# A change to a kernel

A Trainium2 kernel in Tile for eight cores. Each change is traced through the code before it is run; then its result is given, and at the end why.

## The inputs

From the reference program:

~~~python
D_MODEL = 1024
BATCH = 1
SEQ = 256
DEPTH = 2
GRID_W = 64
CTX_LEN = 256
RMS_EPS = 1e-6
ROPE_BASE = 10000.0
FNET_GROUPS = 4
FNET_GROUP_DIM = 64
FNET_WIDTH = FNET_GROUPS * FNET_GROUP_DIM
NA_HEADS = 12
NA_HEAD_DIM = 64
NA_WIDTH = NA_HEADS * NA_HEAD_DIM
NA_KH = 8
NA_KW = 16
NA_KEYW = 2 * NA_KW
NA_NCB = GRID_W // NA_KW
AB_IN = FNET_WIDTH + 3 * NA_WIDTH
AB_OUT = FNET_WIDTH + NA_WIDTH
RET_HEADS = 4
RET_DK = D_MODEL // RET_HEADS
RET_DV = 2 * RET_DK
RET_QK = RET_HEADS * RET_DK
RET_V = RET_HEADS * RET_DV
RET_IN = 2 * RET_QK + 2 * RET_V
RET_CHUNK = 128
N_EXPERTS = 16
N_GROUPS = 4
EXPERTS_PER_GROUP = N_EXPERTS // N_GROUPS
TOP_K = 2
D_EXPERT = D_MODEL // 2
kernel_name = 'hybrid_fnet_natten_retnet_moe_dit'
_drawn_inputs = setup_float32
def setup_float32(seed: int = 0) -> dict:
    key = jax.random.key(0)
    ks = jax.random.split(key, 20)
    n_even = (DEPTH + 1) // 2
    n_odd = DEPTH // 2
    def nrm(k, shape, scale):
        return jax.random.normal(k, shape, jnp.float32) * scale
    base_decay = -(5.0 + jnp.arange(RET_HEADS, dtype=jnp.float32)) * math.log(2.0)
    return {
        'x': nrm(ks[0], (BATCH, SEQ, D_MODEL), 1.0),
        'c': nrm(ks[1], (BATCH, D_MODEL), 1.0),
        'ctx': nrm(ks[2], (BATCH, CTX_LEN, D_MODEL), 1.0),
        'c_ctx': nrm(ks[3], (D_MODEL,), 1.0),
        'ada_w': nrm(ks[4], (DEPTH, D_MODEL, 6 * D_MODEL), 0.5 * D_MODEL ** -0.5),
        'ada_b': nrm(ks[5], (DEPTH, 6 * D_MODEL), 0.02),
        'norm_g': 1.0 + nrm(ks[6], (DEPTH, 2, D_MODEL), 0.02),
        'final_norm_g': 1.0 + nrm(ks[7], (D_MODEL,), 0.02),
        'mixab_w_in': nrm(ks[8], (n_even, D_MODEL, AB_IN), D_MODEL ** -0.5),
        'mixab_w_out': nrm(ks[9], (n_even, AB_OUT, D_MODEL), AB_OUT ** -0.5),
        'na_rpb': nrm(ks[10], (n_even, NA_HEADS, 2 * NA_KH - 1, 2 * NA_KW - 1), 0.1),
        'ret_w_in': nrm(ks[11], (n_odd, D_MODEL, RET_IN), D_MODEL ** -0.5),
        'ret_w_out': nrm(ks[12], (n_odd, RET_V, D_MODEL), RET_V ** -0.5),
        'ret_decay': base_decay[None, None, :] + nrm(ks[13], (n_odd, 2, RET_HEADS), 0.05),
        'router_w': nrm(ks[14], (D_MODEL, N_EXPERTS), D_MODEL ** -0.5),
        'router_b': nrm(ks[15], (N_EXPERTS,), 0.01),
        'moe_w1': nrm(ks[16], (DEPTH, N_EXPERTS, D_MODEL, D_EXPERT), D_MODEL ** -0.5),
        'moe_w3': nrm(ks[17], (DEPTH, N_EXPERTS, D_MODEL, D_EXPERT), D_MODEL ** -0.5),
        'moe_w2': nrm(ks[18], (DEPTH, N_EXPERTS, D_EXPERT, D_MODEL), D_EXPERT ** -0.5),
    }
def setup_float32(seed=0):
    import zlib
    import numpy as np
    out = dict(_drawn_inputs(seed))
    spreads = {}
    factors = {'final_norm_g': 2.863, 'na_rpb': 8.0}
    for name, (base, spread) in spreads.items():
        noise = np.random.default_rng([zlib.crc32(name.encode()), seed]).standard_normal(out[name].shape)
        drawn = base * np.exp(spread * noise) if base else spread * noise
        out[name] = __import__('jax').numpy.asarray(drawn.astype(out[name].dtype))
    for name, factor in factors.items():
        out[name] = (out[name] * factor).astype(out[name].dtype)
    return out
def setup_inputs():
    return {k: jnp.asarray(v).astype(jnp.bfloat16) for k, v in setup_float32(0).items()}
~~~

## The kernel

This version passes the check below. Parts that the changes do not touch are left out, as marked.

~~~python
import contextlib
import ml_dtypes
import numpy as np
import concourse.bass as bass
from concourse import mybir
BF = mybir.dt.bfloat16
F32 = mybir.dt.float32
I32 = mybir.dt.int32
ALU = mybir.AluOpType
AF = mybir.ActivationFunctionType
AX = mybir.AxisListType
GROUPS = [list(range(8))]
EPS = 1e-6
NK = 8
def input_shard_spec():
    e = ("core_a", "core_b", "hbm")
    return {
        "moe_w1": (None, e, None, None),
        "moe_w3": (None, e, None, None),
        "moe_w2": (None, e, None, None),
    }
def _bf(a):
    return np.ascontiguousarray(a.astype(np.float32)).astype(ml_dtypes.bfloat16)
def _consts():
# ... lines 25 to 31 left out
    iota1 = np.tile(np.arange(1, 129)[None, :], (128, 1))
# ... lines 33 to 65 left out
def kernel(tc, ins, outs):
# ... lines 67 to 76 left out
    with contextlib.ExitStack() as stack:
        W = stack.enter_context(tc.sbuf_pool(name="w", bufs=1))
        C = stack.enter_context(tc.sbuf_pool(name="c", bufs=1))
        PM = stack.enter_context(tc.psum_pool(name="pm", bufs=4))
        PT = stack.enter_context(tc.psum_pool(name="pt", bufs=2))
        PS = stack.enter_context(tc.psum_pool(name="ps", bufs=2))
        phase = [None]
        def new_phase(nm):
            if phase[0] is not None:
                phase[0].close()
            phase[0] = contextlib.ExitStack()
            a = phase[0].enter_context(tc.sbuf_pool(name=nm, bufs=1, reuse_waits="tile"))
            b = phase[0].enter_context(tc.sbuf_pool(name=nm + "2", bufs=2, reuse_waits="tile"))
            return a, b
        S, S2 = new_phase("pa")
        def mmp(shape=(128, 512)):
            return PM.tile(list(shape), F32, name="mm", tag="mm")
        def smp(shape):
            return PS.tile(list(shape), F32, name="sm", tag="sm")
        def trp(shape):
            return PT.tile(list(shape), BF, name="tr", tag="tr")
        def collect(pairs, outs_, inc=16):
            with tc.collective(replica_groups=GROUPS, shared_outs=[o[:] for o in outs_], sems=1) as cc:
                (recv,) = cc.sems
                tot = 0
                for o, i, kw in pairs:
                    tot += cc.remote_dma_broadcast_einops(o, i, remote_sem=recv, **kw)
                cc.wait_inc(recv, tot, acquire=[o[:] for o in outs_])
        def bc(ap, shape):
            return ap.to_broadcast(shape)
        def after(dst, src, sync_=True):
            cls = mybir.DependencyClass.Sync if sync_ else mybir.DependencyClass.NoSync
            tc.add_manual_dep(dst.ins, src.ins.name, mybir.DependencyInfo(cls, mybir.DependencyReason.DATA), reason="pace")
        pid_v = dve.partition_id()
        pending = []
        def pump(n, src=None):
            for _ in range(min(n, len(pending))):
                d = pending.pop(0)()
                if src is not None:
                    after(d, src)
        wz = C.tile([128, 512], BF, name="wz")
        pool_e.memset(wz[:], 0.0)
        inv1024 = C.tile([128, 128], BF, name="inv1024")
        pool_e.memset(inv1024[:], 1.0 / 1024)
        def keep_warm(n, src=None):
            d = mmp()
            for _ in range(n):
                i = pe.matmul(d[:], wz[:, 0:128], wz[:], start=True, stop=True)
                if src is not None:
                    after(i, src, False)
        def split(w):
            return w.rearrange("(k p) c -> p k c", p=128)
        crow = S.tile([16, 128], BF, name="crow")
        sync.dma_start(out=crow[0:8, :], in_=ins["c"][0].rearrange("(a b) -> a b", b=128))
        act.dma_start(out=crow[8:16, :], in_=ins["c_ctx"][:].rearrange("(a b) -> a b", b=128))
        ident = C.tile([128, 128], BF, name="ident")
        sync.dma_start(out=ident[:], in_=ident_d[:, :])
        xin = S.tile([128, 4, 1024], BF, name="xin")
# ... lines 135 to 137 left out
        ada0a = W.tile([128, 8, 256], BF, name="ada0a")
        sync.dma_start(out=ada0a[:], in_=split(adaw[0, :, bass.ds(pid * 256, 256)]))
        adb0a = S.tile([1, 256], BF, name="adb0a")
        sync.dma_start(out=adb0a[:], in_=adab[0:1, bass.ds(pid * 256, 256)])
        sync.dma_start(out=xin[:, 2:4], in_=ins["ctx"][0].rearrange("(t p) d -> p t d", p=128))
        grow = S.tile([40, 128], BF, name="grow")
        sync.dma_start(out=grow[0:32, :], in_=ins["norm_g"].rearrange("l j (a b) -> (l j a) b", b=128))
        sync.dma_start(out=grow[32:40, :], in_=ins["final_norm_g"][:].rearrange("(a b) -> a b", b=128))
        dec = C.tile([128, 2], BF, name="dec")
        sync.dma_start(out=dec[:], in_=bass.AP(ins["ret_decay"], pid // 2, [[0, 128], [4, 2]]))
        win = ins["mixab_w_in"][0]
        wab = S.tile([128, 8, 512], BF, name="wab")
        def wcol(dst, off, n=64):
            return sync.dma_start(out=wab[:, :, dst:dst + n], in_=split(win[:, bass.ds(off, n)]))
        pa, pb = pid * 64, (pid // 2) * 64 + 512
# ... lines 153 to 157 left out
        corf = C.tile([128, 36], F32, name="corf")
        pending.append(lambda: sync.dma_start(out=corf[:], in_=cf_d[bass.ds(pid, 1)].rearrange("o p c -> (o p) c")))
        corb = C.tile([128, 64], BF, name="corb")
        pending.append(lambda: sync.dma_start(out=corb[:], in_=cs_d[bass.ds(pid, 1)].rearrange("o p c -> (o p) c")))
        hsel, hsel8 = corf[:, 0:2], corf[:, 2:4]
        xown = S.tile([64, 1024], BF, name="xown")
        pending.append(lambda: sync.dma_start(out=xown[0:32, :], in_=ins["x"][0, bass.ds(pid * 32, 32), :]))
        pending.append(lambda: sync.dma_start(out=xown[32:64, :], in_=ins["ctx"][0, bass.ds(pid * 32, 32), :]))
        cb = C.tile([128, 1920], BF, name="cb")
# ... lines 167 to 172 left out
        hA = S.tile([128, 2, 256], BF, name="hA")
        hB = S.tile([128, 256], BF, name="hB")
        def hank(dst, off):
            src = bass.AP(rpb, off, [[1, 64], [31, 4], [1, 64]])
            return sync.dma_start(out=dst.rearrange("p (a b) -> p a b", a=4), in_=src)
# ... lines 178 to 182 left out
        ada0b = W.tile([128, 8, 512], BF, name="ada0b")
        adb0b = C.tile([1, 512], BF, name="adb0b")
        a0b = split(adaw[0, :, bass.ds(pid * 512 + 2048, 512)])
        wout = ins["mixab_w_out"][0]
        wo = W.tile([128, 10, 1024], BF, name="wo")
        wob = wo[64:128, 0:8, :].rearrange("p (a b) c -> p a b c", b=2)
        rwb = C.tile([128, 8, 16], BF, name="rwb")
        rbb = C.tile([64, 16], BF, name="rbb")
        base = C.tile([128, 256], F32, name="base")
# ... lines 192 to 205 left out
        def expert(l, j):
            tl = {}
            for key, kk in (("moe_w1", 8), ("moe_w3", 8), ("moe_w2", 4)):
                v = split(ins[key][l, j])
                h = kk // 2
                def ld(first, key=key, kk=kk, v=v, h=h):
                    if first:
                        tl[key] = W.tile([128, kk, 4096 // kk], BF, name="%s_%d%d" % (key, l, j), tag="%s_%d" % (key, j))
                        return sync.dma_start(out=tl[key][:, 0:h], in_=v[:, 0:h])
                    return sync.dma_start(out=tl[key][:, h:], in_=v[:, h:])
# ... lines 216 to 218 left out
        def experts_of(l):
            at = len(pending)
            ex = [expert(l, j) for j in range(2)]
            e = pending[at:]
            pending[at:] = e[0:4] + e[6:10] + e[4:6] + e[10:12]
            return ex
        ex0 = experts_of(0)
        adb1 = C.tile([1, 768], BF, name="adb1")
        ada1 = {}
        def ld_ada1(i):
            ada1[i] = W.tile([128, 8, 256 + 256 * i], BF, name="ada1%d" % i, tag="ada0%s" % "ab"[i])
            return sync.dma_start(out=ada1[i][:], in_=split(adaw[1, :, bass.ds(pid * 768 + 256 * i, 256 + 256 * i)]))
# ... lines 231 to 236 left out
        wr = W.tile([128, 8, 1024], BF, name="wr")
        for i, off in enumerate(((pid // 2) * 256, (pid // 2) * 256 + 1024, pid * 256 + 2048, pid * 256 + 4096)):
            pending.append(lambda i=i, off=off: sync.dma_start(out=wr[:, :, 256 * i:256 * i + 256], in_=split(rw[:, bass.ds(off, 256)])))
        crope = C.tile([128, 4, 2, 256], BF, name="crope")
# ... lines 241 to 243 left out
        def ld_wo2(i):
            if i % 4 == 0:
                wo2[i // 4] = W.tile([128, 8, 1024], BF, name="wo2%d" % i, tag="wo2a" if i == 0 else "wo")
            q = i % 4
            return sync.dma_start(out=wo2[i // 4][:, 2 * q:2 * q + 2], in_=rwo[:, 2 * i:2 * i + 2])
        for i in range(8):
            pending.append(lambda i=i: ld_wo2(i))
        ex1 = experts_of(1)
        keep_warm(4)
        warm = C.tile([128, 2], F32, name="warm")
        dve.memset(warm[:], 1.0)
        def preload(func, src=None):
            i = act.activation(warm[0:1, 1:2], warm[0:1, 0:1], func)
            if src is not None:
                after(i, src, False)
            return i
        def ln_exp_set(src=None):
            i = act.preload_act_table_set("natural_log_exp_and_others")
            if src is not None:
                after(i, src, False)
        ln_exp_set()
        epsc = C.tile([128, 1], F32, name="epsc")
# ... lines 266 to 268 left out
        th = S.tile([128, 16], F32, name="th")
        th_i = act.activation(th[:], rt[:], AF.Exp, scale=-1.0)
        ex = C.tile([128, 2], F32, name="dex")
        after(act.activation(ex[:], dec[:], AF.Exp), th_i, False)
        lgm = C.tile([128, 2], F32, name="lgm")
        ln_i = act.activation(lgm[:], ex[:], AF.Ln, scale=-1.0, bias=1.0)
        nlb = C.tile([128, 1], F32, name="nlb")
        dve.tensor_scalar(nlb[:], lgm[:, 1:2], -1.0, None, op0=ALU.mult)
        scd = S.tile([128, 16], F32, name="scd")
        dve.tensor_scalar(scd[:], th[:], 1e30, 1.0, op0=ALU.min, op1=ALU.add)
        scr = S.tile([128, 16], F32, name="scr")
        dve.reciprocal(scr[:], scd[:])
        sc = C.tile([128, 8, 2], BF, name="sc")
# ... lines 282 to 285 left out
        vec = C.tile([128, 40], F32, name="vec")
        dve.tensor_copy(vec[:], grt[:])
        one2 = C.tile([1, 2], BF, name="one2")
# ... lines 289 to 291 left out
        def ada_part(wt, bt, n, nm):
            return ada_finish(ada_matmul(wt, bt, n, nm), n, nm)
        def ada_matmul(wt, bt, n, nm):
            ps = smp([128, n, 2])
            for t in range(n):
                for k in range(NK):
                    mi = pe.matmul(ps[:, t, :], wt(t, k), sc[:, k, :], start=(k == 0), stop=False)
                    if nm == "mc" and k == 0:
                        after(mi, box["tr"], False)
                ai = pe.matmul(ps[:, t, :], bt[0:1, t * 128:(t + 1) * 128], one2[:], start=False, stop=True)
            if nm == "mc":
                keep_warm(4, ai)
            return ps
        def ada_finish(ps, n, nm, src=None):
            my = C.tile([128, n, 2], F32, name=nm + "m")
            ada_ready.append(dve.tensor_copy(my[:], ps[:]))
            if src is not None:
                after(ada_ready[-1], src, False)
            al = C.tile([128, 8, n, 2], F32, name=nm + "a")
            collect([(al[:], my[:], dict(repeat="R p t v -> S p R t v"))], [al])
            return al[:].rearrange("p r t v -> p (r t) v")
        def scaled(gi, scv, nm):
            o = C.tile([128, 8, 2], F32, name=nm)
            dve.scalar_tensor_tensor(o[:], in0=scv, scalar=1.0, in1=bc(gv[:, gi, :].unsqueeze(2), [128, 8, 2]), op0=ALU.add, op1=ALU.mult)
            return o
        modA = ada_part(lambda t, k: ada0a[:, k, t * 128:(t + 1) * 128], adb0a, 2, "ma")
        pump(n_first, ada_ready[0])
        def rsqrt(ms_ap, p, n, nm):
            l_ = C.tile([p, n], F32, name=nm + "l", tag="rl%d_%d" % (p, n))
            act.activation(l_[:], ms_ap, AF.Ln, bias=epsc[0:p, :])
            r_ = C.tile([p, n], F32, name=nm + "r", tag="rr%d_%d" % (p, n))
            return r_, act.activation(r_[:], l_[:], AF.Exp, scale=-0.5)
        ss = S.tile([128, 4], F32, name="ss")
        xn = S.tile([128, 4, 1024], BF, name="xn")
# ... lines 326 to 334 left out
        xm = S.tile([128, 8, 512], BF, name="xm")
        for k in range(NK):
            tp = trp([128, 512]) if k % 2 else PM.tile([128, 512], BF, name="xtp", tag="mm")
# ... lines 338 to 352 left out
        qA = S.tile([64, 512], BF, name="qA")
        act.activation(qA[:], q_ps[0:64, :], AF.Copy, scale=0.125)
        qB = S.tile([128, 2, 128], BF, name="qB")
        qb4 = q_ps[64:128, :].rearrange("p (v h t) -> p v h t", v=2, h=2)
        qbt = S.tile([128, 2, 128], F32, name="qbt")
        act.activation(qbt[64:128], qb4[:, :, 0, :], AF.Copy, scale=hsel8[64:128, 0:1])
        dve.scalar_tensor_tensor(qB[64:128], in0=qb4[:, :, 1, :], scalar=hsel8[64:128, 1:2], in1=qbt[64:128], op0=ALU.mult, op1=ALU.add)
        kAB = S.tile([128, 512], BF, name="kAB")
# ... lines 361 to 365 left out
        vAB = S.tile([128, 4, 128], BF, name="vAB")
        pump(3, dve.tensor_copy(vAB[:], v_ps[:]))
        hmA = S.tile([128, 2, 256], BF, name="hmA")
        hmB = S.tile([128, 256], BF, name="hmB")
# ... lines 370 to 372 left out
        ob = S.tile([128, 8, 2, 32], BF, name="ob")
        def att_a(i, qap, kp, hm, lat, npump):
# ... lines 375 to 378 left out
            if lat:
                pe.matmul(s_ps[:, 0:256], flip, hm, start=False, stop=True)
            nm = S.tile([128, 1], F32, name="nm%d" % i)
            dve.tensor_reduce(nm[:], s_ps[:, 0:n], axis=AX.X, op=ALU.max, negate=True)
            pr = S.tile([128, 512], BF, name="pr%d" % i)
            sm = S.tile([128, 1], F32, name="sms%d" % i)
            ei = act.activation(pr[:, 0:n], s_ps[:, 0:n], AF.Exp, bias=nm[:], accum_out=sm[:])
            pump(npump, ei)
            ri = S.tile([128, 1], F32, name="ri%d" % i)
            dve.reciprocal(ri[:], sm[:])
            dg = S.tile([128, 128], BF, name="dg%d" % i)
            dve.tensor_scalar(dg[:], ident[:], ri[:], None, op0=ALU.mult)
            return pr, dg, ei
        def att_b(i, pr, dg, lat, vcol, writes):
            kk = range(4) if lat else range(2, 4)
            m = len(kk)
            pt_ps = PT.tile([128, 4, 128], F32, name="ptp", tag="tr")
            for c in range(m):
                pe.matmul(pt_ps[:, c, :], pr[:, c * 128:(c + 1) * 128], dg[:], start=True, stop=True)
            pt = S.tile([128, 4, 128], BF, name="pt%d" % i, tag="pt%d" % (i % 3))
# ... lines 399 to 405 left out
        def wA(t, v):
            def f(oo):
                dve.tensor_copy(ob[0:64, 4 * t:4 * t + 4, v, :], oo.rearrange("p (s t) -> p s t", t=32))
            return f
        def wB(v):
            def f(oo):
                src = oo.rearrange("p (s t) -> p s t", t=32)
                dve.tensor_scalar(ob[64:128, 0:4, v, :], src, hsel[64:128, 0:1], None, op0=ALU.mult)
                dve.tensor_scalar(ob[64:128, 4:8, v, :], src, hsel[64:128, 1:2], None, op0=ALU.mult)
            return f
        heads = [(qA[:, 0:128], kAB[0:64], hmA[:, 0, :], True, 0), (qA[:, 128:256], kAB[0:64], hmA[:, 1, :], True, 0),
                 (qB[64:128, 0, :], kAB[64:128], hmB[:], True, 0), (qA[:, 256:384], kAB[0:64], None, False, 0),
                 (qA[:, 384:512], kAB[0:64], None, False, 0), (qB[64:128, 1, :], kAB[64:128], None, False, 0)]
        fin = [(0, wA(0, 0)), (0, wA(1, 0)), (64, wB(0)), (0, wA(0, 1)), (0, wA(1, 1)), (64, wB(1))]
        st = {}
        for i in range(9):
            if i < 6:
                st[i] = att_a(i, *heads[i])
            if i == 4:
# ... lines 425 to 427 left out
                fa = S.tile([128, 512], BF, name="fa")
# ... lines 429 to 431 left out
            if i == 6:
# ... lines 433 to 435 left out
                z = S.tile([128, 4, 2, 2, 16], BF, name="z")
# ... lines 437 to 446 left out
        fy = S.tile([32, 8, 2, 32], BF, name="fy")
        act.activation(fy[:].rearrange("p s v t -> p v s t"), fo_ps[:].rearrange("p v (s t) -> p v s t", t=32), AF.Copy, scale=1.0 / 128)
        A2 = scaled(1, modB[:, 16:24, :], "A2")
        def merged(ap3, v):
            return ap3.rearrange("p k v -> p (k v)") if v == 2 else ap3[:, :, 0]
        def dense(ap3, v, nm):
            o = C.tile([128, 8 * v], F32, name=nm)
            dve.tensor_copy(o[:].rearrange("p (k v) -> p k v", v=v), ap3[:, :, 0:v])
            return o[:]
        rw32 = C.tile([128, 8, 16], F32, name="rw32")
        after(dve.tensor_copy(rw32[:], rwb[:]), ada_ready[1], False)
        ident32 = C.tile([128, 128], F32, name="ident32")
        after(dve.tensor_copy(ident32[:], ident[:]), ada_ready[1], False)
        rb32 = C.tile([64, 16], F32, name="rb32")
        after(dve.tensor_copy(rb32[:], rbb[:]), ada_ready[1], False)
        def prep_route(l, v, A, B):
            n = 32 * v
            kv = lambda ap: ap.rearrange("p k (v t) -> p (k v) t", v=v)
            bx = C.tile([128, 8, n], F32, name="bx%d" % l, tag="bx")
            dve.tensor_copy(kv(bx[:]), bc(B.unsqueeze(2), [128, 8 * v, 32]))
            bxb = C.tile([128, 8, n], BF, name="bxb%d" % l, tag="bxb")
            bxb_i = dve.tensor_copy(bxb[:], bx[:])
            if l == 0:
                pidt = C.tile([128, 2], F32, name="pidt")
                after(dve.tensor_copy(pidt[:], vec[:, bass.ds(pid_v * 2, 2)]), bxb_i, False)
            rwa = C.tile([128, v, 8, 16], F32, name="rwa%d" % l, tag="rwa")
            A3_ = A.rearrange("p (k v) -> p k v", v=v)
            for i in range(v):
                dve.tensor_tensor(rwa[:, i], rw32[:], bc(A3_[:, :, i:i + 1], [128, 8, 16]), op=ALU.mult)
            brow = C.tile([n, 1024], F32, name="brow%d" % l, tag="brow")
            for h in range(2):
                b_ps = mmp([n, 512])
                for k in range(4):
                    pe.matmul(b_ps[:, k * 128:(k + 1) * 128], bxb[:, 4 * h + k, :], ident[:], start=True, stop=True)
                act.copy(brow[:, h * 512:(h + 1) * 512], b_ps[:])
            br_ps = mmp([n, 16])
            for k in range(NK):
                pe.matmul(br_ps[:], bx[:, k, :], rw32[:, k, :], start=(k == 0), stop=(k == NK - 1))
            br16 = C.tile([n, 16], F32, name="br16%d" % l, tag="br16")
            act.copy(br16[:], br_ps[:])
            return br16, brow, rwa, bxb_i
        prep0 = prep_route(0, 2, merged(A2[:], 2), dense(modB[:, 8:16, :], 2, "b2"))
        keep_warm(2, fo_i)
        hT = C.tile([128, 8, 2, 32], F32, name="hT")
        ot = trp([128, 8, 64])
        for k in range(NK):
            ot_i = pe.transpose(ot[:, k, :], xown[:, k * 128:(k + 1) * 128], ident[0:64, 0:64])
            after(ot_i, lastmm, False)
        after(dve.tensor_copy(hT[:].rearrange("p k v t -> p k (v t)"), ot[:]), prep0[3], False)
        obr = C.tile([128, 8, 64], BF, name="obr")
        fyr = C.tile([128, 2, 64], BF, name="fyr")
# ... lines 498 to 500 left out
        S, S2 = new_phase("pb")
        D = C.tile([128, 4, 256], BF, name="D")
        def decay_table(t, src):
            up = S2.tile([128, 256], F32, name="dup")
            un = S2.tile([128, 256], F32, name="dun")
            after(dve.tensor_scalar(up[:], base[:], -128.0 * t, 0.0, op0=ALU.add, op1=ALU.max), src, False)
            after(dve.tensor_scalar(un[:], base[:], -128.0 * t, 0.0, op0=ALU.add, op1=ALU.min), src, False)
            dve.tensor_scalar(up[:], up[:], lgm[:, 0:1], None, op0=ALU.mult)
            dve.scalar_tensor_tensor(up[:], in0=un[:], scalar=nlb[:], in1=up[:], op0=ALU.mult, op1=ALU.add)
            act.activation(D[:, t, :], up[:], AF.Exp)
            blk = D[:, t, 128 * t:128 * t + 128]
            dve.scalar_tensor_tensor(blk, in0=ident[:], scalar=1.0, in1=blk, op0=ALU.add, op1=ALU.mult)
            bi = S2.tile([128, 2], F32, name="dbi")
            dve.tensor_scalar(bi[:, 0:1], lgm[:, 0:1], 256.0 - 128.0 * t, None, op0=ALU.mult)
            dve.tensor_scalar(bi[:, 1:2], lgm[:, 1:2], 256.0 + 128.0 * t, None, op0=ALU.mult)
            ef = S2.tile([128, 256], F32, name="def", tag="dup")
            eb = S2.tile([128, 256], F32, name="deb", tag="dun")
            act.activation(ef[:], base[:], AF.Exp, scale=lgm[:, 0:1], bias=bi[:, 0:1])
            act.activation(eb[:], base[:], AF.Exp, scale=nlb[:], bias=bi[:, 1:2])
            dve.tensor_tensor(D[:, 2 + t, :], ef[:], eb[:], op=ALU.add)
        def kvx(ap, v):
            return ap.rearrange("p k (v t) -> p (k v) t", v=v)
        def gated(src, A, v, nm, dt):
            res = []
            for q in range(2):
                kvs = slice(4 * q * v, (4 * q + 4) * v)
                sq = S.tile([128, 4, 32 * v], BF, name="gq%s%d" % (nm, q))
                act.activation(sq[:], src[q][:], AF.Square)
                ha = S.tile([128, 4, 32 * v], dt, name="ga%s%d" % (nm, q))
                last = dve.tensor_tensor(kvx(ha[:], v), kvx(src[q][:], v), bc(A[:, kvs].unsqueeze(2), [128, 4 * v, 32]), op=ALU.mult)
                res.append((sq, ha))
            return res, last
        def mix_route(l, v, lhs, rhs_list, h_in, g, A, prepped, np_):
            n, nt = 32 * v, 2 * v
            nkk = len(rhs_list)
            T = lambda nm, *sh: S.tile([n] + list(sh), F32, name=nm + str(l))
            kv = lambda ap: ap.rearrange("p k (v t) -> p (k v) t", v=v)
            br16, brow, rwa, _ = prepped
            tick = S.tile([1, 2], BF, name="tick%d" % l)
            pump(np_, dve.tensor_copy(tick[:], rhs_list[0][0:1, 0:2]))
            yh = []
            for h in range(2):
# ... lines 543 to 548 left out
            hn = C.tile([128, 8, n], F32, name="hn%d" % l)
            ss_ps = mmp([n, 1])
            lg_ps = [mmp([n, 16]) for i in range(v)]
            xts = []
            for h in range(2):
                ks = slice(4 * h, 4 * h + 4)
                kvs = slice(4 * h * v, (4 * h + 4) * v)
                t_ = S.tile([128, 4, n], F32, name="gt%d%d" % (l, h), tag="pgt%d" % h)
                dve.tensor_tensor(kv(t_[:]), kv(yh[h][:]), bc(g[:, kvs].unsqueeze(2), [128, 4 * v, 32]), op=ALU.mult)
                dve.tensor_tensor(hn[:, ks], t_[:], h_in[:, ks], op=ALU.add)
                sq = S.tile([128, 4, n], BF, name="sqr%d%d" % (l, h))
                act.activation(sq[:], hn[:, ks], AF.Square)
                hab = S.tile([128, 4, n], BF, name="hab%d%d" % (l, h))
                dve.tensor_tensor(kv(hab[:]), kv(hn[:, ks]), bc(A[:, kvs].unsqueeze(2), [128, 4 * v, 32]), op=ALU.mult)
                xt_ps = trp([n, 512])
                for k in range(4):
# ... lines 565 to 569 left out
                for k in range(4):
                    tr_i = pe.transpose(xt_ps[:, k * 128:(k + 1) * 128], hab[:, k, :], ident[:])
                xts.append(xt_ps)
            keep_warm(5 if v == 2 else 18, tr_i)
            r, _ = rsqrt(ss_ps[:], n, 1, "rst")
            lgs = T("lgs", 16)
            for i in range(v):
                pr_ = slice(32 * i, 32 * i + 32)
                dve.scalar_tensor_tensor(lgs[pr_, :], in0=lg_ps[i][pr_, :], scalar=r[pr_, :], in1=br16[pr_, :], op0=ALU.mult, op1=ALU.add)
            e = T("e", 16)
            preload(AF.Tanh, act.activation(e[:], lgs[:], AF.Exp, scale=-1.0))
            xs = [S.tile([n, 512], BF, name="xs%d%d" % (l, h)) for h in range(2)]
            def evac_x(h):
                return dve.scalar_tensor_tensor(xs[h][:], in0=xts[h][:], scalar=r[:], in1=brow[:, h * 512:(h + 1) * 512], op0=ALU.mult, op1=ALU.add)
            evac_x(0)
            e1 = T("e1", 16)
            dve.tensor_scalar(e1[:], e[:], 1e30, 1.0, op0=ALU.min, op1=ALU.add)
            s = T("s", 16)
            dve.reciprocal(s[:], e1[:])
            b = T("b", 4, 4)
            dve.tensor_tensor(b[:].rearrange("p g e -> p (g e)"), s[:], rb32[0:n, :], op=ALU.add)
            pr = T("prs", 4, 6)
            dve.tensor_tensor(pr[:, :, 0:3], b[:, :, 0:3], b[:, :, 1:4], op=ALU.add)
            dve.tensor_tensor(pr[:, :, 3:5], b[:, :, 0:2], b[:, :, 2:4], op=ALU.add)
            dve.tensor_tensor(pr[:, :, 5:6], b[:, :, 0:1], b[:, :, 3:4], op=ALU.add)
            gs = T("gs", 4)
            dve.tensor_reduce(gs[:], pr[:], axis=AX.X, op=ALU.max)
# ... lines 597 to 600 left out
            mb = T("mbb", 4, 4)
            dve.tensor_tensor(mb[:], b[:], bc(pen[:].unsqueeze(2), [n, 4, 4]), op=ALU.add)
            t8 = T("t8", 8)
            mbf = mb[:].rearrange("p g e -> p (g e)")
            dve.max(t8[:], mbf)
            gate = T("gate", 17)
            gate_i = dve.scalar_tensor_tensor(gate[:, 0:16], in0=mbf, scalar=t8[:, 1:2], in1=s[:], op0=ALU.is_ge, op1=ALU.mult, accum_out=gate[:, 16:17])
            after(evac_x(1), gate_i, False)
            xall = [S.tile([128, nt, 512], BF, name="xall%d%d" % (l, h)) for h in range(2)]
            gall = S.tile([128, nt, 17], F32, name="gall%d" % l)
            with tc.collective(replica_groups=GROUPS, shared_outs=[xall[0][:], xall[1][:], gall[:]], sems=3) as cc:
                parts = [(xall[0], xs[0]), (gall, gate), (xall[1], xs[1])]
                incs = [cc.remote_dma_broadcast_einops(o[:], i[:], remote_sem=cc.sems[q], repeat="R (t p) f -> S (R p) t f", sizes={"p": 16})
                        for q, (o, i) in enumerate(parts)]
                for q in (1, 0, 2):
                    cc.wait_inc(cc.sems[q], incs[q], acquire=[parts[q][0][:]])
            box["tr"] = tr_i
            return hn, xall, gall
        iotaf = iota1
        box = {}
        def make_modc():
            box["ps"] = ada_matmul(lambda t, k: ada1[0][:, k, t * 128:(t + 1) * 128] if t < 2 else ada1[1][:, k, (t - 2) * 128:(t - 1) * 128], adb1, 6, "mc")
        def moe(xall, gall, nt, ex, l, np_, h_in, g):
            ntok = nt * 128
            ns = 128 if nt > 2 else 96
            sel = gall[:, :, bass.ds(pid_v * 2, 2)].rearrange("p t j -> p j t")
            mk = S.tile([128, 2, nt], BF, name="mk%d" % l)
            pump(np_, dve.tensor_scalar(mk[:], sel, 0.0, None, op0=ALU.is_gt))
            pos = smp([128, 2, nt])
            pe.matmul(pos[:], tri, mk[:], start=True, stop=False)
            for t in range(nt - 1):
                for j in range(2):
                    pe.matmul(pos[:, j, t + 1:nt], ones, bc(mk[:, j, t:t + 1], [128, nt - 1 - t]), start=False, stop=(t == nt - 2 and j == 1))
            pm = S.tile([128, 2, nt], F32, name="pm%d" % l)
            dve.scalar_tensor_tensor(pm[:], in0=pos[:], scalar=1.0, in1=mk[:], op0=ALU.add, op1=ALU.mult)
            rden = S.tile([128, nt], F32, name="rden%d" % l)
            dve.reciprocal(rden[:], gall[:, :, 16])
            mine = S.tile([128, 2, nt], F32, name="mine%d" % l)
            dve.tensor_tensor(mine[:], sel, bc(rden[:].unsqueeze(1), [128, 2, nt]), op=ALU.mult)
            mhi = S.tile([128, 2, nt], BF, name="mhi%d" % l)
            dve.tensor_copy(mhi[:], mine[:])
            mlo = S.tile([128, 2, nt], BF, name="mlo%d" % l)
# ... lines 643 to 646 left out
            cnt = S.tile([1, 1], I32, name="cnt%d" % l)
            dve.tensor_reduce(cnt[:], cnt_ps[:], axis=AX.X, op=ALU.max)
            def one_hot(pmx, sfx, ns=128):
                P = S.tile([128, nt, 2, ns], BF, name="P%d%s" % (l, sfx), tag="P")
                for t in range(nt):
                    for j in range(2):
                        p_i = dve.tensor_scalar(P[:, t, j, :], iotaf[:, 0:ns], pmx[:, j, t:t + 1], None, op0=ALU.is_equal)
                return P, p_i
            def gather(P, sfx, ns=128):
                xg = S.tile([128, 8, 2, ns], BF, name="xg%d%s" % (l, sfx), tag="xg")
                for mm_ in range(4):
                    g_ps = mmp([128, 2, 2 * ns])
                    for i in range(2):
                        m = 2 * mm_ + i
                        for t in range(nt):
                            pe.matmul(g_ps[:, i, :], xall[m // 4][:, t, (m % 4) * 128:(m % 4 + 1) * 128], P[:, t].rearrange("p j s -> p (j s)"), start=(t == 0), stop=(t == nt - 1))
                    dst = xg[:, 2 * mm_:2 * mm_ + 2].rearrange("p a j s -> p a (j s)")
                    if mm_ % 2:
                        act.copy(dst, g_ps[:])
                    else:
                        dve.tensor_copy(dst, g_ps[:])
                return xg
            def experts(P, xg, sfx, slot_major=False, ns=128):
                ys, pts, gss, hds = [], [], [], []
                for j in range(2):
# ... lines 672 to 674 left out
                    pgt = S.tile([ns, ntok], BF, name="pgt%d%d%s" % (l, j, sfx), tag="pgt%d" % j)
# ... lines 676 to 680 left out
                    gsl = S.tile([ns, 1], F32, name="gsl%d%d%s" % (l, j, sfx), tag="gsl%d" % j)
# ... lines 682 to 684 left out
                for j in range(2):
                    w1, w3 = ex[j]["moe_w1"], ex[j]["moe_w3"]
                    h1_ps = mmp([128, 4, ns])
                    h3_ps = mmp([128, 4, ns])
# ... lines 689 to 696 left out
                    tt = S2.tile([128, 4, ns], F32, name="tt%s" % sfx, tag="tt")
                    act.activation(tt[:], h1_ps[:], AF.Tanh, scale=0.5)
                    dve.scalar_tensor_tensor(tt[:], in0=tt[:], scalar=1.0, in1=h1_ps[:], op0=ALU.add, op1=ALU.mult)
                    hd = S2.tile([128, 4, ns], BF, name="hd%s" % sfx, tag="hd")
                    hd_i = dve.tensor_tensor(hd[:], tt[:], h3_ps[:], op=ALU.mult)
                    if l == 0 and not sfx:
                        decay_table(j, hd_i)
                    if slot_major:
# ... lines 705 to 707 left out
                        hd = S2.tile([128, 4, 128], BF, name="hdT%s" % sfx, tag="hdT")
                        act.copy(hd[:], ht_ps[:])
                    hds.append(hd)
                for j in range(2):
                    w2 = ex[j]["moe_w2"]
                    y = S.tile([ns, 1024], BF, name="y%d%d%s" % (l, j, sfx), tag="y%d" % j)
                    for c in range(2):
# ... lines 715 to 717 left out
                        if c:
                            dve.tensor_scalar(y[:, 512:1024], y_[:], gss[j][:], None, op0=ALU.mult)
                        else:
                            act.activation(y[:, 0:512], y_[:], AF.Copy, scale=gss[j][:])
                    ys.append(y)
                return ys, pts
            def combine(ys, pts, m):
                o_ps = mmp([128, nt, 8, 16])
                for j in range(2):
                    pe.matmul(o_ps[:].rearrange("p t r q -> p (t r q)"), ys[j][:, m * 128:(m + 1) * 128], pts[j][:], start=(j == 0), stop=(j == 1))
                return o_ps
            P, p_i = one_hot(pm, "", ns)
            if l == 0:
                box["modC"] = ada_finish(box["ps"], 6, "mc", p_i)
            xg = gather(P, "", ns)
            nv = nc.values_load(cnt[0:1, 0:1], min_val=0, max_val=ntok)
            ys, pts = experts(P, xg, "", ns=ns)
            snd = S.tile([128, 2, 8, 4, 16 * nt], BF, name="snd%d" % l, tag="snd")
            rcv = S.tile([128, 2, 8, 4, 16 * nt], BF, name="rcv%d" % l, tag="rcv")
            nv_ = nt // 2
            tv = [slice(2 * u, 2 * u + 2) for u in range(nv_)]
            def snd_at(m):
                return snd[:, m // 4, :, m % 4, :].rearrange("p s (t q) -> p t s q", q=16)
            for m in range(8):
                o_ps = combine(ys, pts, m)
                for u, ts in enumerate(tv):
                    gc = g[:, nv_ * m + u:nv_ * m + u + 1]
                    if m % 2:
                        act.activation(snd_at(m)[:, ts], o_ps[:, ts], AF.Copy, scale=gc)
                    else:
                        dve.tensor_scalar(snd_at(m)[:, ts], o_ps[:, ts], gc, None, op0=ALU.mult)
            with tc.If(nv > ns):
                dve.tensor_scalar(pm[:], pm[:], 128.0 - ns, None, op0=ALU.add)
                with tc.For_i(0, -((ns - ntok) // 128), 1):
                    dve.tensor_scalar(pm[:], pm[:], -128.0, None, op0=ALU.add)
                    Pc, _ = one_hot(pm, "c")
                    ys, pts = experts(Pc, gather(Pc, "c"), "c", True)
                    for m in range(8):
                        o_ps = combine(ys, pts, m)
                        for t in range(nt):
                            u = nv_ * m + t // 2
                            dve.scalar_tensor_tensor(snd_at(m)[:, t], in0=o_ps[:, t], scalar=g[:, u:u + 1], in1=snd_at(m)[:, t], op0=ALU.mult, op1=ALU.add)
            f_ps = [smp([128, 4, 16 * nt]) for hh in range(2)]
            for hh in range(2):
                f_i = pe.matmul(f_ps[hh][:].rearrange("p m t -> p (m t)"), ident32[:], h_in[:, 4 * hh:4 * hh + 4].rearrange("p m t -> p (m t)"), start=True, stop=False)
            if l == 0:
                pump(2, f_i)
            with tc.collective(replica_groups=GROUPS, shared_outs=[rcv[:]], sems=2) as cc:
                incs = [cc.remote_dma_broadcast_einops(rcv[:, hh].rearrange("p r m t -> p r (m t)"), snd[:, hh].rearrange("p s m t -> p s (m t)"),
                                                       remote_sem=cc.sems[hh], rearrange="R p S f -> S p R f") for hh in range(2)]
                for hh in range(2):
                    cc.wait_inc(cc.sems[hh], incs[hh], acquire=[rcv[:, hh]])
            for hh in range(2):
                for r in range(8):
                    fi = pe.matmul(f_ps[hh][:].rearrange("p m t -> p (m t)"), ident[:], rcv[:, hh, r].rearrange("p m t -> p (m t)"), start=False, stop=(r == 7))
                    if hh + r == 0:
                        ln_exp_set(fi)
            return f_ps
        h1, xall0, gall0 = mix_route(0, 2, lambda i: wo[:, i, :], [obr[:, r, :] for r in range(8)] + [fyr[:, c, :] for c in range(2)],
                                           hT[:].rearrange("p k v t -> p k (v t)"), dense(modB[:, 0:8, :], 2, "g1"),
                                           merged(A2[:], 2), prep0, 4)
        make_modc()
        f_ps = moe(xall0, gall0, 4, ex0, 0, 15, h1, dense(modB[:, 24:32, :], 2, "g2"))
        h2 = C.tile([128, 8, 32], F32, name="h2")
        S, S2 = new_phase("pc")
        modC = box["modC"]
        A3 = scaled(2, modC[:, 8:16, :], "A3")
        b3 = dense(modC[:, 0:8, :], 2, "b3")
        res, last = gated(f_ps, merged(A3[:], 2), 2, "n3", F32)
        ss_ps = mmp([128, 64])
# ... lines 788 to 790 left out
        keep_warm(8, ss_i)
        r3, r_i = rsqrt(ss_ps[:], 128, 64, "n3")
        preload(AF.Tanh, r_i)
        x1 = S.tile([128, 8, 64], BF, name="x1")
        x1a = [S.tile([128, 8, 4, 2, 32], BF, name="x1a%d" % q) for q in range(2)]
        for q in range(2):
            ha = res[q][1]
            dve.tensor_tensor(ha[:], ha[:], bc(r3[:].unsqueeze(1), [128, 4, 64]), op=ALU.mult)
            dve.tensor_tensor(kvx(x1[:, 4 * q:4 * q + 4], 2), kvx(ha[:], 2), bc(b3[:, 8 * q:8 * q + 8].unsqueeze(2), [128, 8, 32]), op=ALU.add)
        for q in range(2):
            act.copy(h2[:, 4 * q:4 * q + 4], f_ps[q][:, :, 0:32])
        with tc.collective(replica_groups=GROUPS, shared_outs=[t[:] for t in x1a], sems=2) as cc:
            incs = [cc.remote_dma_broadcast_einops(x1a[q][:].rearrange("p r k v t -> p r (k v t)"), x1[:, 4 * q:4 * q + 4].rearrange("p k t -> p (k t)"),
                                                   remote_sem=cc.sems[q], repeat="R p f -> S p R f") for q in range(2)]
            for q in range(2):
                cc.wait_inc(cc.sems[q], incs[q], acquire=[x1a[q][:]])
        A4 = scaled(3, modC[:, 32:40, :], "A4")
        A4d = dense(A4[:], 1, "A4d")
        prep1 = prep_route(1, 1, A4d, dense(modC[:, 24:32, :], 1, "b4"))
        def xl(k):
            return x1a[k // 4][:, :, k % 4, 0, :]
        def xa(k):
            return x1a[k // 4][:, :, k % 4, :, :].rearrange("p r v t -> p r (v t)")
        k1_ps = [mmp([128, 8, 2, 32]) for m in range(2)]
        q1_ps = [smp([128, 256]) for m in range(2)]
        for kh in range(2):
# ... lines 817 to 819 left out
            if kh == 0:
                for k in range(4):
                    pe.matmul(k1_ps[0][:].rearrange("p r v t -> p r (v t)"), wr[:, k, 256:384], xa(k), start=(k == 0), stop=False)
        kT = S.tile([128, 2, 512], BF, name="kT")
        kraw = S.tile([128, 2, 256], BF, name="kraw")
        qraw = S.tile([128, 2, 256], BF, name="qraw")
# ... lines 826 to 832 left out
        qT = S.tile([128, 2, 256], BF, name="qT")
        def rope(dst, raw, ci, nm):
            sw = mmp([128, 2, 256])
            for m in range(2):
                pe.matmul(sw[:, m, :], swap, raw[:, m, :], start=True, stop=True)
            ta = S2.tile([128, 2, 256], F32, name="ropa")
            tb = S2.tile([128, 2, 256], F32, name="ropb")
            dve.tensor_tensor(ta[:], raw[:], crope[:, ci], op=ALU.mult)
            dve.tensor_tensor(tb[:], sw[:], crope[:, ci + 1], op=ALU.mult)
            dve.tensor_tensor(dst, ta[:], tb[:], op=ALU.add)
        rope(qT[:], qraw, 0, "q")
        rope(kT[:, :, 0:256], kraw, 2, "k")
        vR = S.tile([128, 4, 256], BF, name="vR")
        vT = S.tile([128, 2, 2, 8, 32], BF, name="vT")
# ... lines 847 to 851 left out
        for c in range(2):
# ... lines 853 to 856 left out
            act.copy(vR[:, 2 * c:2 * c + 2, :], vt_ps[:])
        g_ps = smp([128, 2, 256])
        for m in range(2):
            for k in range(NK):
                pe.matmul(g_ps[:, m, :].rearrange("p (r t) -> p r t", t=32), wr[:, k, 768 + m * 128:768 + (m + 1) * 128], xl(k), start=(k == 0), stop=(k == NK - 1))
        tg = S.tile([128, 2, 256], F32, name="tg")
        ln_exp_set(act.activation(tg[:], g_ps[:], AF.Tanh, scale=0.5))
        sd = S.tile([128, 4, 256], BF, name="sd")
        for kk in range(4):
# ... lines 866 to 869 left out
        sg = S.tile([128, 2, 256], F32, name="sg")
        after(dve.scalar_tensor_tensor(sg[:], in0=tg[:], scalar=1.0, in1=g_ps[:], op0=ALU.add, op1=ALU.mult), sd_i, False)
        o_ps = [PT.tile([128, 256], F32, name="ops%d" % m, tag="tr") for m in range(2)]
        for kk in range(4):
            for m in range(2):
                pe.matmul(o_ps[m][:], vR[:, kk, m * 128:(m + 1) * 128], sd[:, kk, :], start=(kk == 0), stop=(kk == 3))
        ub = S.tile([128, 8, 64], BF, name="ub")
        uss = S.tile([128, 8, 32], F32, name="uss")
        osq = S.tile([128, 2, 256], BF, name="osq")
        def ub_m(m):
            dve.tensor_tensor(ub[:, :, 32 * m:32 * m + 32], o_ps[m][:].rearrange("p (s t) -> p s t", t=32), sg[:, m, :].rearrange("p (s t) -> p s t", t=32), op=ALU.mult)
        def sq_m(m):
            act.activation(osq[:, m, :], o_ps[m][:], AF.Square, scale=float(np.sqrt(2.0)))
        ub_m(0)
        sq_m(1)
# ... lines 885 to 891 left out
        ur = S.tile([128, 8, 64], BF, name="ur")
        usr = S.tile([128, 8, 32], F32, name="usr")
        collect([(ur[:], ub[:], dict(rearrange="R p S f -> S p R f")), (usr[:], uss[:], dict(rearrange="R p S f -> S p R f"))], [ur, usr])
        ssr = usr[:].rearrange("p (h e) t -> p h e t", e=2)
        sst = S.tile([128, 4, 32], F32, name="sst")
        sst_i = dve.tensor_tensor(sst[:], ssr[:, :, 0, :], ssr[:, :, 1, :], op=ALU.add)
        pump(3, sst_i)
        rr, _ = rsqrt(sst[:].rearrange("p h t -> p (h t)"), 128, 128, "rr")
        rr3 = rr[:].rearrange("p (h t) -> p h t", t=32)
        us = C.tile([128, 8, 2, 32], BF, name="us")
# ... lines 902 to 904 left out
            for m in range(2):
                dve.scalar_tensor_tensor(usv[:, :, e, m, :], in0=urv[:, :, e, m, :], scalar=0.5, in1=rr3, op0=ALU.mult, op1=ALU.mult)
        S, S2 = new_phase("pd")
        h3, xall1, gall1 = mix_route(1, 1, lambda i: wo2[i // 8][:, i % 8, :], [us[:, i // 2, i % 2, :] for i in range(16)],
                                           h2[:], dense(modC[:, 16:24, :], 1, "g3"),
                                           A4d, prep1, 1)
        f1_ps = moe(xall1, gall1, 2, ex1, 1, 99, h3, dense(modC[:, 40:48, :], 1, "g4"))
        res, last = gated(f1_ps, gv[:, 4, :], 1, "n5", BF)
        ss_ps = mmp([32, 1])
        fts = []
        for q in range(2):
            for k in range(4):
                pe.matmul(ss_ps[:], res[q][0][:, k, :], inv1024[:, 0:1], start=(q + k == 0), stop=(q * 4 + k == 7))
            ft = trp([32, 512])
            for k in range(4):
                pe.transpose(ft[:, k * 128:(k + 1) * 128], res[q][1][:, k, :], ident[:])
            fts.append(ft)
        r5, _ = rsqrt(ss_ps[:], 32, 1, "n5")
        fs = [S.tile([32, 512], BF, name="fs%d" % q) for q in range(2)]
        act.activation(fs[0][:], fts[0][:], AF.Copy, scale=r5[:])
        dve.tensor_scalar(fs[1][:], fts[1][:], r5[:], None, op0=ALU.mult)
        fall = [W.tile([32, 8, 512], BF, name="fall%d" % q, tag="moe_w%d_0" % (1 + 2 * q)) for q in range(2)]
        with tc.collective(replica_groups=GROUPS, shared_outs=[t[:] for t in fall], sems=2) as cc:
            incs = [cc.remote_dma_broadcast_einops(fall[q][:], fs[q][:], remote_sem=cc.sems[q], repeat="R p f -> S p R f") for q in range(2)]
            for q in range(2):
                cc.wait_inc(cc.sems[q], incs[q], acquire=[fall[q][:]])
        for q in range(2):
            sync.dma_start(out=outs[0][0, :, q * 512:(q + 1) * 512].rearrange("(r p) f -> p r f", p=32), in_=fall[q][:])
        phase[0].close()
~~~

## The check

Each version is built for the chip and then run in the instruction-level simulator with its race detector on. The run must end, and the outputs must be finite and agree with the reference within bounds. A version can fail by a data race, a semaphore race, a deadlock, NaN or inf, wrong values, a read of memory that it has not written, or a refusal by the build. The simulator fills memory that was never written with NaN and refuses most reads of bytes that still belong to an earlier tile. Tile gives a tile its slot at its first write; tiles of one tag take their slots in the order in which the code first writes them, while other ready work may be reordered; a deadlock over slots is found when the kernel is built. The race detector takes semaphore waits and drains, with what follows from them, as order. Queue order serves between TensorE's matmuls and transposes, except in the row-tile case below; on another engine it does not order a compute instruction's write after an earlier compute instruction's read, whatever the distance. It also counts as data races, when nothing orders them, two engines on one PSUM bank and 32-partition quadrant, reads included; two matmuls from different row tiles of one tiling mode into one bank and quadrant; and two Pool instructions in which different Q7 cores both read or both write the same 16 partitions, the cores being counted from each operand's start partition. A wait on an engine's compute instruction covers its earlier compute instructions. Most reads of SBUF or PSUM bytes last written under another tensor's name are refused, padding included.

## Change 1, to the kernel above

~~~diff
--- before.py
+++ after.py
@@ -580,8 +580,14 @@
             preload(AF.Tanh, act.activation(e[:], lgs[:], AF.Exp, scale=-1.0))
             xs = [S.tile([n, 512], BF, name="xs%d%d" % (l, h)) for h in range(2)]
             def evac_x(h):
-                return dve.scalar_tensor_tensor(xs[h][:], in0=xts[h][:], scalar=r[:], in1=brow[:, h * 512:(h + 1) * 512], op0=ALU.mult, op1=ALU.add)
+                if v == 1:
+                    act.activation(xs[h][:], xts[h][:], AF.Copy, scale=r[:])
+                    return
+                xf = S.tile([n, 512], F32, name="xf%d" % h)
+                act.activation(xf[:], xts[h][:], AF.Copy, scale=r[:])
+                nc.gpsimd.tensor_tensor(xs[h][:], xf[:], brow[:, h * 512:(h + 1) * 512], op=ALU.add)
             evac_x(0)
+            evac_x(1)
             e1 = T("e1", 16)
             dve.tensor_scalar(e1[:], e[:], 1e30, 1.0, op0=ALU.min, op1=ALU.add)
             s = T("s", 16)
@@ -605,7 +611,6 @@
             dve.max(t8[:], mbf)
             gate = T("gate", 17)
             gate_i = dve.scalar_tensor_tensor(gate[:, 0:16], in0=mbf, scalar=t8[:, 1:2], in1=s[:], op0=ALU.is_ge, op1=ALU.mult, accum_out=gate[:, 16:17])
-            after(evac_x(1), gate_i, False)
             xall = [S.tile([128, nt, 512], BF, name="xall%d%d" % (l, h)) for h in range(2)]
             gall = S.tile([128, nt, 17], F32, name="gall%d" % l)
             with tc.collective(replica_groups=GROUPS, shared_outs=[xall[0][:], xall[1][:], gall[:]], sems=3) as cc:
@@ -620,7 +625,7 @@
         box = {}
         def make_modc():
             box["ps"] = ada_matmul(lambda t, k: ada1[0][:, k, t * 128:(t + 1) * 128] if t < 2 else ada1[1][:, k, (t - 2) * 128:(t - 1) * 128], adb1, 6, "mc")
-        def moe(xall, gall, nt, ex, l, np_, h_in, g):
+        def moe(xall, gall, nt, ex, l, np_, h_in, g, bias=None):
             ntok = nt * 128
             ns = 128 if nt > 2 else 96
             sel = gall[:, :, bass.ds(pid_v * 2, 2)].rearrange("p t j -> p j t")
@@ -661,7 +666,14 @@
                         for t in range(nt):
                             pe.matmul(g_ps[:, i, :], xall[m // 4][:, t, (m % 4) * 128:(m % 4 + 1) * 128], P[:, t].rearrange("p j s -> p (j s)"), start=(t == 0), stop=(t == nt - 1))
                     dst = xg[:, 2 * mm_:2 * mm_ + 2].rearrange("p a j s -> p a (j s)")
-                    if mm_ % 2:
+                    if bias is not None:
+                        for i in range(2):
+                            m = 2 * mm_ + i
+                            if i:
+                                act.activation(dst[:, i], g_ps[:, i], AF.Identity, bias=bias[:, m:m + 1])
+                            else:
+                                dve.tensor_scalar(dst[:, i], g_ps[:, i], bias[:, m:m + 1], None, op0=ALU.add)
+                    elif mm_ % 2:
                         act.copy(dst, g_ps[:])
                     else:
                         dve.tensor_copy(dst, g_ps[:])
@@ -795,8 +807,10 @@
         x1a = [S.tile([128, 8, 4, 2, 32], BF, name="x1a%d" % q) for q in range(2)]
         for q in range(2):
             ha = res[q][1]
-            dve.tensor_tensor(ha[:], ha[:], bc(r3[:].unsqueeze(1), [128, 4, 64]), op=ALU.mult)
-            dve.tensor_tensor(kvx(x1[:, 4 * q:4 * q + 4], 2), kvx(ha[:], 2), bc(b3[:, 8 * q:8 * q + 8].unsqueeze(2), [128, 8, 32]), op=ALU.add)
+            m_i = dve.tensor_tensor(ha[:], ha[:], bc(r3[:].unsqueeze(1), [128, 4, 64]), op=ALU.mult)
+            if q:
+                after(m_i, x_i, False)
+            x_i = dve.tensor_tensor(kvx(x1[:, 4 * q:4 * q + 4], 2), kvx(ha[:], 2), bc(b3[:, 8 * q:8 * q + 8].unsqueeze(2), [128, 8, 32]), op=ALU.add)
         for q in range(2):
             act.copy(h2[:, 4 * q:4 * q + 4], f_ps[q][:, :, 0:32])
         with tc.collective(replica_groups=GROUPS, shared_outs=[t[:] for t in x1a], sems=2) as cc:
@@ -806,7 +820,8 @@
                 cc.wait_inc(cc.sems[q], incs[q], acquire=[x1a[q][:]])
         A4 = scaled(3, modC[:, 32:40, :], "A4")
         A4d = dense(A4[:], 1, "A4d")
-        prep1 = prep_route(1, 1, A4d, dense(modC[:, 24:32, :], 1, "b4"))
+        b4 = dense(modC[:, 24:32, :], 1, "b4")
+        prep1 = prep_route(1, 1, A4d, b4)
         def xl(k):
             return x1a[k // 4][:, :, k % 4, 0, :]
         def xa(k):
@@ -908,7 +923,7 @@
         h3, xall1, gall1 = mix_route(1, 1, lambda i: wo2[i // 8][:, i % 8, :], [us[:, i // 2, i % 2, :] for i in range(16)],
                                            h2[:], dense(modC[:, 16:24, :], 1, "g3"),
                                            A4d, prep1, 1)
-        f1_ps = moe(xall1, gall1, 2, ex1, 1, 99, h3, dense(modC[:, 40:48, :], 1, "g4"))
+        f1_ps = moe(xall1, gall1, 2, ex1, 1, 99, h3, dense(modC[:, 40:48, :], 1, "g4"), b4)
         res, last = gated(f1_ps, gv[:, 4, :], 1, "n5", BF)
         ss_ps = mmp([32, 1])
         fts = []
@@ -920,14 +935,18 @@
                 pe.transpose(ft[:, k * 128:(k + 1) * 128], res[q][1][:, k, :], ident[:])
             fts.append(ft)
         r5, _ = rsqrt(ss_ps[:], 32, 1, "n5")
-        fs = [S.tile([32, 512], BF, name="fs%d" % q) for q in range(2)]
-        act.activation(fs[0][:], fts[0][:], AF.Copy, scale=r5[:])
-        dve.tensor_scalar(fs[1][:], fts[1][:], r5[:], None, op0=ALU.mult)
-        fall = [W.tile([32, 8, 512], BF, name="fall%d" % q, tag="moe_w%d_0" % (1 + 2 * q)) for q in range(2)]
-        with tc.collective(replica_groups=GROUPS, shared_outs=[t[:] for t in fall], sems=2) as cc:
-            incs = [cc.remote_dma_broadcast_einops(fall[q][:], fs[q][:], remote_sem=cc.sems[q], repeat="R p f -> S p R f") for q in range(2)]
-            for q in range(2):
+        fs = [S.tile([32, 256], BF, name="fs%d" % q) for q in range(4)]
+        for q in range(4):
+            src = fts[q // 2][:, (q % 2) * 256:(q % 2) * 256 + 256]
+            if q in (1, 2):
+                act.activation(fs[q][:], src, AF.Copy, scale=r5[:])
+            else:
+                dve.tensor_scalar(fs[q][:], src, r5[:], None, op0=ALU.mult)
+        fall = [W.tile([32, 8, 256], BF, name="fall%d" % q, tag="moe_w%d_%d" % (1 + 2 * (q // 2), q % 2)) for q in range(4)]
+        with tc.collective(replica_groups=GROUPS, shared_outs=[t[:] for t in fall], sems=4) as cc:
+            incs = [cc.remote_dma_broadcast_einops(fall[q][:], fs[q][:], remote_sem=cc.sems[q], repeat="R p f -> S p R f") for q in range(4)]
+            for q in range(4):
                 cc.wait_inc(cc.sems[q], incs[q], acquire=[fall[q][:]])
-        for q in range(2):
-            sync.dma_start(out=outs[0][0, :, q * 512:(q + 1) * 512].rearrange("(r p) f -> p r f", p=32), in_=fall[q][:])
+        for q in range(4):
+            (sync, act)[q % 2].dma_start(out=outs[0][0, :, q * 256:(q + 1) * 256].rearrange("(r p) f -> p r f", p=32), in_=fall[q][:])
         phase[0].close()
~~~

### Trace

1. Diff, hunk by hunk.
- `evac_x`: l=0 becomes an ACT copy into new fp32 `xf0/1` plus a Pool add of `brow`; l=1 becomes an ACT copy only. Both calls precede the gate chain.
- `after(evac_x(1), gate_i, False)` is removed.
- `moe` gains `bias`; in `gather`, ACT and DVE each evacuate half of each `g_ps` bank.
- In `pc`, a NoSync edge is added between DVE products.
- `b4` is named and passed to `moe`.
- Tail: `fs` is four [32,256] tiles, `fall` takes four W tags, sems are 4, and four output DMAs alternate sync/act.

2. `evac_x`, l=0: n=64. `xts[h]` is a bf16 PSUM tile read by ACT with `scale=r[:]`, a [64,1] fp32 tile; the output `xf` is SBUF fp32. Pool then reads `xf` and `brow`, both SBUF, and writes `xs`. Is a Pool operand in PSUM? No: `brow` is a `C.tile` filled by `act.copy`. All three start at partition 0 with 64 rows, so core k (0..3) keeps its own 16 partitions in both adds. The Trainium skill's warning that consecutive Pool instructions are no barrier between Q7 cores concerns reads of another core's rows, which does not arise here.

3. Who orders `xf`, `xs` and `brow`? All are tile accesses. ACT→Pool on `xf`, Pool→remote DMA on `xs`, and Pool read of `brow0`→ACT write of `brow1` (tag "brow", one slot) are tracked RAW and WAR dependencies. The removed `after` was NoSync and carried no wait. At l=1 `evac_x` returns None, but no caller uses the result.

4. Slots of tag "tr": `xts[0]` and `xts[1]` take the two buffers. Their evacuation needs only `r` (for l=0 also `brow`, off the PSUM path), so they release earlier than before. Could ACT wait behind something that needs those slots? The preceding exp needs `lgs`, from `lg_ps`, `r` and `br16`; none needs a later "tr" tile. No cycle forms.

5. Space: `xf0`, `xf1` add 2*2048 = 4096 B to `pb`. W: 4096+8192+20480+16384+16384+6*8192 = 114688. Printed C tiles, with small ones padded to 32 B, come to about 37500 (`brow`, `crope`, `cb` the largest).
`pb` S: xall 8192, snd 8192, rcv 8192, xg 4096, y 4096, xf 4096, P 2048, pgt 2048, xs 2048, squares and `hab` 2048, the rest about 1400: 46460. S2, two buffers: 2*(1024+1024+32+2048+1024+1024) = 12352. `pb` is about 58800, the sum about 211000 against about 208 KiB.
That is close, and left-out lines may hold more tiles. Compare `pa`, which fitted: xin, wab, xn, xm 32768; six `pr` 6144; pt 3072; xown 2048; six `dg` 1536; about a dozen tiles of 512 to 1024 B and small ones: about 58700 printed, beside the same W and C. The new `pb` is therefore about as large as an already accepted phase. The total cannot be settled to the byte; nothing printed exceeds the limit.

6. Bias moved, l=1. Formerly `xs = xt*r + brow`, where `brow[:, m*128+p]` is column m of B at partition p (`bxb[:, 4*h+k, :]` against `ident`). Now `xg[p, m, slot] = sum(P*xs) + bias[p, m]`. m=0: `xall[0]` columns 0..127 with `bias[:, 0:1]`; m=3: columns 384..511 with `bias[:, 3:4]`; m=7: `xall[1]` columns 384..511 with `bias[:, 7:8]`. `dense(modC[:, 24:32, :], 1, "b4")` is [128,8], so indices and layout match. Does another consumer of `xall1` miss the bias? Within the printed code only `gather` reads it, and the logits use `br16`.

7. Empty slots now receive the bias instead of zero. Does that leak? The slot's `P` column is zero. The y row is scaled by `gss[j]` and combined through `pts`; their construction is left out, but both represent the slot's token selection, and values stay finite. A zero gate or zero selector row removes the row in `combine`. The overflow loop calls `gather(Pc, "c")` in the same closure and adds the bias once per gathered token too.

8. `gather` operands: ns=96 gives `g_ps` [128,2,192] fp32, 1536 B, one bank; `dst[:, i]` and `g_ps[:, i]` are both [128,192]. For "c", ns=128: 2048 B, still one bank. DVE reads half 0 and ACT half 1 of one bank; the Trainium skill says reads against reads collide as well. The two accesses are to one tile, and Tile orders any same-bank pair of two engines within a tensor, so they become sequential rather than overlapping. `AF.Identity` with a [128,1] fp32 bias is legal, and that function is listed as filler in every table set.

9. `b4` lives in C, one slot, its own name, written by `dense` before `prep_route` and never reallocated. `brow1` is now written but unread, which harms nothing.

10. NoSync edge: at q=0 `x_i` is set; at q=1 `m_i` follows `x_i` on DVE. `x_i` at q=0 needs `res[0]`, `r3` and `b3`, nothing from q=1. No cycle, and real data waits remain Tile's.

11. Tail. `src` for q=0..3: `fts[0]` columns 0..255 (DVE), 256..511 (ACT), `fts[1]` 0..255 (ACT), 256..511 (DVE). Each bank is shared by two readers within one tensor, ordered as in step 8. `fs` totals 4*512 B, unchanged.

12. Tags: q=0 "moe_w1_0", q=1 "moe_w1_1", q=2 "moe_w3_0", q=3 "moe_w3_1"; all exist from `expert`. Could a peer write `fall1` while this core still reads expert 1's w1? `fall1` takes the slot only after `ex1` releases it, and `shared_outs` covers all four tiles, the same protocol that serves "moe_w1_0". The last readers are the l=1 experts, including the loop; none depends on `fall`. A shape of [32,8,256] bf16 is 4096 B in an 8192 B slot.

13. Semaphores: one per q, each waited to its own `incs[q]` with `acquire`; no sharing. Four in one collective exceeds the three used elsewhere; no printed limit is reached. Output q covers columns 256q..256q+255, q=3 ending at 1024; token r*32+p matches. `act.dma_start` is already used for `crow`. Each `fall[q]` is fully written by eight senders of 256 columns.

14. Weighing: no fault follows from the printed lines. Residual doubts are `pb` space (step 5) and four collective semaphores. The riskiest new access is the split ACT/DVE read of one PSUM bank, closed by both halves belonging to one `g_ps` or `fts` tile. The forecast is that the version will pass.

Verdict before the run: it passes the check (chance of passing: 84 in 100).

### Result

The version passed the check.

## Why change 1 passed

A near version was refused by the build:

~~~text
ValueError: I-840: Engine Pool is invalid for TensorScalarPtr instruction. Must be DVE. A scalar_tensor_tensor runs only on the Vector engine (DVE), and the compiler refuses the program. Use nc.vector.scalar_tensor_tensor
~~~

From that version to this one (the hunks that bear on the fault; 5 others are left out):

~~~diff
--- before.py
+++ after.py
@@ -581,6 +581,12 @@
             xs = [S.tile([n, 512], BF, name="xs%d%d" % (l, h)) for h in range(2)]
             def evac_x(h):
-                return nc.gpsimd.scalar_tensor_tensor(xs[h][:], in0=xts[h][:], scalar=r[:], in1=brow[:, h * 512:(h + 1) * 512], op0=ALU.mult, op1=ALU.add)
+                if v == 1:
+                    act.activation(xs[h][:], xts[h][:], AF.Copy, scale=r[:])
+                    return
+                xf = S.tile([n, 512], F32, name="xf%d" % h)
+                act.activation(xf[:], xts[h][:], AF.Copy, scale=r[:])
+                nc.gpsimd.tensor_tensor(xs[h][:], xf[:], brow[:, h * 512:(h + 1) * 512], op=ALU.add)
             evac_x(0)
+            evac_x(1)
             e1 = T("e1", 16)
             dve.tensor_scalar(e1[:], e[:], 1e30, 1.0, op0=ALU.min, op1=ALU.add)
~~~

The riskiest place is the Pool work in `evac_x`: both what Pool is asked to execute and where its operands lie. In the passing version `act.activation(xf[:], xts[h][:], AF.Copy, scale=r[:])` does the scaling on ScalarE and takes the data out of PSUM into an fp32 `S.tile`. Pool is then left with `nc.gpsimd.tensor_tensor(xs[h][:], xf[:], brow[:, h * 512:(h + 1) * 512], op=ALU.add)`, a plain add of two SBUF operands into SBUF. The `v == 1` branch uses ACT alone.

The near version gave Pool the fused form, `nc.gpsimd.scalar_tensor_tensor` with `in0=xts[h][:]`. The build refused it: "Engine Pool is invalid for TensorScalarPtr instruction. Must be DVE." The deciding rule comes from the message: a scalar_tensor_tensor runs only on the Vector engine. The message names no line; that call is the only one in the shown difference that fits, and the version without it was built and passed. In the kernel before the change the same fused form stood on `dve`, which protected it.

A second rule, from the Trainium skill's PSUM page, is that GpSimd cannot access PSUM. The refused call also broke that through `xts`, which `trp` allocates in PSUM, but the message does not speak of it, so that refusal is not run. Splitting the operation removes both problems.

On a chip. No chip run of this version is shown, and a pass in the simulator leaves that open.

The trace in hindsight. The forecast was right. Step 2 decided the Pool question: it showed ACT reading `xts` and Pool reading only `xf` and `brow`. It did not separately ask whether the instruction itself is allowed on Pool, which is the rule the near version met. The pass settles step 5's space doubt and step 13's four collective semaphores for this build. Step 7 rested on left-out lines for `gss` and `pts`, and step 5 on a total it could not complete.

To carry over. When a fused instruction that reads PSUM moves to Pool, check both the instruction's allowed engine and the memory of each operand; here a ScalarE scaled copy into SBUF followed by a Pool `tensor_tensor` met both rules.
